# A change to a kernel

A Trainium2 kernel in raw Bass. Each change is traced through the code before it is run; then its result is given, and at the end why.

## The inputs

From the reference program:

~~~python
D_MODEL = 1024
BATCH = 1
SEQ = 256
DEPTH = 2
N_MIXERS = 2
MIX_WIDTH = 2 * D_MODEL
EPS = 1e-6
MEM_LEN = 256
MEM_HEADS = 4
MEM_WIDTH = MIX_WIDTH // 4
MEM_HEAD_DIM = MEM_WIDTH // MEM_HEADS
SSD_HEAD_DIM = 64
SSD_INNER = MIX_WIDTH - MEM_WIDTH
SSD_HEADS = SSD_INNER // SSD_HEAD_DIM
SSD_GROUPS = 4
SSD_HEADS_PER_GROUP = SSD_HEADS // SSD_GROUPS
SSD_STATE = 128
SSD_CONV = 4
SSD_CHUNK = 128
SSD_CONV_DIM = SSD_INNER + 2 * SSD_GROUPS * SSD_STATE
SSD_IN = SSD_INNER + SSD_CONV_DIM + SSD_HEADS + MEM_WIDTH
SB_HEAD_DIM = 128
SB_WIDTH = MIX_WIDTH - MEM_WIDTH
SB_HEADS = SB_WIDTH // SB_HEAD_DIM
SB_BLOCK = 128
SB_IN = 3 * SB_WIDTH + MEM_WIDTH
FFN_HIDDEN = ((-(-8 * D_MODEL // 3) + 255) // 256) * 256
N_SSD_LAYERS = (DEPTH + 1) // 2
N_SB_LAYERS = DEPTH // 2
kernel_name = "hybrid_ssd_stickbreak_memxattn_trunk"
~~~

The reference program's inputs, by name, type and shape:

~~~text
x: float32 [1, 256, 1024]
mem: float32 [1, 256, 1024]
mix_norm_g: float32 [2, 1024]
ffn_norm_g: float32 [2, 1024]
mem_norm_g: float32 [1024]
mem_w_kv: float32 [2, 1024, 1024]
mem_q_norm_g: float32 [2, 128]
mem_k_norm_g: float32 [2, 128]
ssd_w_in: float32 [1, 1024, 4632]
ssd_conv_w: float32 [1, 4, 2560]
ssd_conv_b: float32 [1, 2560]
ssd_dt_bias: float32 [1, 24]
ssd_a_log: float32 [1, 24]
ssd_d: float32 [1, 24]
ssd_norm_g: float32 [1, 1536]
ssd_w_out: float32 [1, 2048, 1024]
sb_w_in: float32 [1, 1024, 5120]
sb_q_norm_g: float32 [1, 128]
sb_k_norm_g: float32 [1, 128]
sb_w_out: float32 [1, 2048, 1024]
ffn_w_gate_up: float32 [2, 1024, 5632]
ffn_w_down: float32 [2, 2816, 1024]
~~~

## The kernel

This version passes the check below. Parts that the changes do not touch are left out, as marked.

~~~python
from contextlib import ExitStack
import concourse.bass as bass
from concourse import mybir
P = 128
SEQ, D, MEM = 256, 1024, 256
TOK = SEQ // P
KT = D // P
MIX = 2 * D
MEM_W = MIX // 4
MEM_HEADS = 4
INNER = MIX - MEM_W
GROUPS, STATE, HP = 4, 128, 64
HEADS = INNER // HP
HPG = HEADS // GROUPS
GW = INNER // GROUPS
CONV = 4
CONV_DIM = INNER + 2 * GROUPS * STATE
SB_HEADS = INNER // P
FFN = ((-(-8 * D // 3) + 255) // 256) * 256
EPS = 1e-6
FT = CONV_DIM // P
MT = MIX // P
HT = FFN // P
SCALE = float(P) ** -0.5
RING = 4
COLS = 512
UNIT_KT = 4
QM0 = INNER + CONV_DIM
DTQ = (HEADS + MEM_W) // 2
XB = INNER
IN0 = [("dtq0", QM0, DTQ), ("dtq1", QM0 + DTQ, DTQ),
       ("B", XB + INNER, COLS), ("C", XB + INNER + COLS, COLS),
       ("xs0", XB, COLS), ("xs1", XB + COLS, COLS), ("xs2", XB + 2 * COLS, COLS),
       ("km0", 0, COLS), ("vm0", MEM_W, COLS), ("km1", 0, COLS), ("vm1", MEM_W, COLS),
       ("z0", 0, COLS), ("z1", COLS, COLS), ("z2", 2 * COLS, COLS)]
IN1 = [("qm1", 3 * INNER, COLS)] + [(f"k{j}", INNER + j * COLS, COLS) for j in range(3)] + \
      [b for j in range(3) for b in ((f"q{j}", j * COLS, COLS), (f"v{j}", 2 * INNER + j * COLS, COLS))]
FFN_BLOCKS = FFN // 256
OUT0_ROWS = [12, 14, 0, 2, 4, 6, 8, 10]
OUT1_ROWS = [0, 2, 4, 6, 8, 10, 12, 14]
DOWN_ROWS = list(range(0, HT, 2))
U_IN0 = 0
U_OUT0 = U_IN0 + 2 * len(IN0)
U_FFN0 = U_OUT0 + len(OUT0_ROWS)
U_DOWN0 = U_FFN0 + 2 * FFN_BLOCKS
U_IN1 = U_DOWN0 + len(DOWN_ROWS)
U_OUT1 = U_IN1 + 2 * len(IN1)
U_FFN1 = U_OUT1 + len(OUT1_ROWS)
U_DOWN1 = U_FFN1 + 2 * FFN_BLOCKS
UNITS = U_DOWN1 + len(DOWN_ROWS)
U_SEG = 17
# ... lines 52 to 59 left out
PLAN = {u: [] for u in range(-1, UNITS)}
def _plan():
    def at(u, *steps):
        PLAN[u] += steps
    def block_end(name):
        names = [n for n, _, _ in IN0]
        if name in names:
            return U_IN0 + 2 * names.index(name) + 1
        return U_IN1 + 2 * [n for n, _, _ in IN1].index(name) + 1
    def input_transposes(u, p):
        at(u, *[("xT", p, t, h) for t in range(TOK) for h in range(2)])
# ... lines 71 to 95 left out
    at(17, ("xsn", 2, 0), ("xsn", 2, 1))
    at(17, ("hT", "km0", 0), ("hT", "km0", 1))
    gc = [(g, c) for g in range(GROUPS) for c in range(TOK)]
    for i in range(len(gc) + 2):
        if 1 <= i <= len(gc):
            at(U_SEG + i, ("seg", *gc[i - 1]))
        if i >= 2:
            g, c = gc[i - 2]
            at(U_SEG + i, ("yd", g, c))
            at(U_SEG + i, ("yo", g) if c else ("st", g))
    at(21, ("hT", "km1", 0), ("hT", "km1", 1))
    def memory_attention(l, u_scores, u_p0, u_o0, u_p1, u_o1):
        for u, (hp, t) in zip(u_scores, [(0, 0), (0, 1), (1, 0), (1, 1)]):
            at(u, ("sc", l, hp, t))
        at(u_p0, ("pT", l, 0), ("pT", l, 1))
        at(u_o0, ("mo", l, 0))
        at(u_p1, ("pT", l, 2), ("pT", l, 3))
        at(u_o1, ("mo", l, 1))
    at(26, ("gate", 0))
    memory_attention(0, (22, 23, 24, 25), 26, 27, 27, 27)
    at(27, ("gate", 1))
    at(28, *[("yT", j) for j in range(3)])
    at(29, *[("yT", j) for j in range(3, 6)])
    input_transposes(U_FFN0 - 1, 1)
    for l, u in ((0, U_FFN0), (1, U_FFN1)):
        for j in range(FFN_BLOCKS):
            at(u + 2 * j + 2, ("ffnT", l, j))
    input_transposes(U_IN1 - 1, 2)
    for n in ("qm1", "k0", "k1", "k2", "q0", "q1", "q2"):
        at(block_end(n) + 2, ("hT", n, 0), ("hT", n, 1))
    u = block_end("v0") + 1
    late = []
    for p in range(SB_HEADS // 2):
        a, b = 2 * p, 2 * p + 1
        at(u, ("z", a), ("z", b))
        at(u + 1, ("C", a), ("C", b))
        late += [(u + 2, ("O", a), ("O", b))]
        u += 2
    for step in late:
        at(*step)
    e = block_end("q2")
    memory_attention(1, (e, e, e + 2, e + 2), e + 4, e + 6, e + 7, e + 8)
    input_transposes(U_FFN1 - 1, 3)
_plan()
NO_BANK = ("gate", "silu", "seg")
USES = {s: i for i, s in enumerate(s for u in sorted(PLAN) for s in PLAN[u] if s[0] not in NO_BANK)}
NAT = {"qm0": ("hT", "qm0", 1), "B": ("xb", 0, 1), "C": ("xb", 1, 1), "xs0": ("xb", 2, 1),
       "xs1": ("xb", 3, 1), "xs2": ("xb", 4, 1), "km0": ("hT", "km0", 1), "km1": ("hT", "km1", 1)}
NAT.update({n: ("hT", n, 1) for n in ("qm1", "k0", "k1", "k2", "q0", "q1", "q2")})
NAT_ORDER = list(NAT)
HEAD_NORMS = [n for n in NAT_ORDER if n[0] in "kq"]
CONV_TILES = [12, 16, 0, 4, 8]
def trunk(nc, x, mem, mix_norm_g, ffn_norm_g, mem_norm_g, mem_w_kv, mem_q_norm_g, mem_k_norm_g,
          ssd_w_in, ssd_conv_w, ssd_conv_b, ssd_dt_bias, ssd_a_log, ssd_d, ssd_norm_g, ssd_w_out,
          sb_w_in, sb_q_norm_g, sb_k_norm_g, sb_w_out, ffn_w_gate_up, ffn_w_down, out):
    F, R, I32 = mybir.dt.float32, mybir.dt.float32r, mybir.dt.int32
    ACT, ALU, AX = mybir.ActivationFunctionType, mybir.AluOpType, mybir.AxisListType
    ctx = ExitStack()
    with ctx:
        def sb(name, shape, dt=F):
            return ctx.enter_context(nc.sbuf_tensor(name, shape, dt))
        def under(specs):
            guards = [nc.sbuf_tensor(*s) for s in specs]
            made = [g.__enter__() for g in guards]
            for g in reversed(guards):
                g.__exit__(None, None, None)
            return made
        UW = UNIT_KT * COLS
# ... lines 164 to 168 left out
        xr = sb("xr", [P, TOK, D])
# ... lines 170 to 176 left out
        ones = sb("ones", [P, P])
        ROWS_A, ROWS_B = 80 + 20 + 8, 16 + 12 + 6
        vrow = sb("vrow", [P, 3, P])
# ... lines 180 to 184 left out
        def cols(n):
            taken[0] += n
            return small[:, taken[0] - n:taken[0]]
        bias_b, alog_b, d_b = cols(HEADS), cols(HEADS), cols(HEADS)
# ... lines 189 to 203 left out
        bcT, xsT, bn, gm, xpad, xdte, seg = under(
            [("bcT", [P, 8, SEQ], F), ("xsT", [P, 4, SEQ], F), ("bn", [P, 4, P], F),
             ("gm", [P, GROUPS, 2, P], F), ("xpad", [P, 2, HPG, P], F), ("xdte", [P, GW], F),
             ("seg", [P, 2, HPG, P], F)])
# ... lines 208 to 210 left out
        zs = sb("zs", [P, TOK, INNER])
# ... lines 212 to 218 left out
        memn = zs[:, :, 0:D]
# ... lines 220 to 224 left out
        def qmT(l, h):
            return qmT0[:, h:h + 2, :] if l == 0 else hg[h // 2][:].rearrange("p (a b) t -> p a (b t)", a=2)
        acc = [[ctx.enter_context(nc.psum_tensor(f"acc{i}{j}", [P, COLS], F)) for j in range(2)]
               for i in range(2)]
        bank = [ctx.enter_context(nc.psum_tensor(f"bank{i}", [P, COLS], F)) for i in range(4)]
        cs_rows = nc.dram_tensor("cs_rows", (TOK * GROUPS, HPG * P), F, kind="Internal").ap()
        sems = {}
        def S(name):
            if name not in sems:
                sems[name] = ctx.enter_context(nc.semaphore(name))
            return sems[name]
        raw_landed = [S(f"raw_landed{i}") for i in range(RING)]
        hi_ready, lo_ready, unit_used = S("hi_ready"), S("lo_ready"), S("unit_used")
        acc_done = S("acc_done")
        acc_free = [S(f"acc_free{i}") for i in range(2)]
        bank_full = [S(f"bank_full{i}") for i in range(4)]
        bank_read = [S(f"bank_read{i}") for i in range(4)]
        def col_unit(w, c0, width, half):
            rows = w[half * UNIT_KT * P:(half + 1) * UNIT_KT * P, c0:c0 + width]
            return rows.rearrange("(t p) n -> p t n", p=P)
        def gate_up_unit(l, j, half):
            return [col_unit(ffn_w_gate_up[l], g * FFN + j * 256, 256, half) for g in range(2)]
        def row_unit(w, kt):
            return w[kt * P:(kt + 2) * P, :].rearrange("(t p) n -> p t n", p=P)
        SRC = []
# ... lines 250 to 259 left out
        LANDED = []
        for u, (src, _) in enumerate(SRC):
            LANDED.append((LANDED[u - RING] if u >= RING else 0) + 16 * (2 if isinstance(src, list) else 1))
        ENDS = {}
        for i, (name, _, width) in enumerate(IN0):
            ENDS[U_IN0 + 2 * i + 1] = ("block", A_IN0 + i, name, width)
        for i, (name, _, width) in enumerate(IN1):
# ... lines 267 to 277 left out
        def wait_acc(eng, u, j, rows_j=None):
            kind, a = ENDS[u][:2]
            if j == (3 if kind == "rows" else 1):
                eng.wait_ge(unit_used, u + 1)
            else:
                eng.wait_ge(acc_done, done_before[a] + j + 1)
        ROWS_AT = [A_OUT0, A_DOWN0, A_OUT1, A_DOWN1]
        MODE = {}
# ... lines 286 to 294 left out
        def wait_acc_read(eng, a, j):
            eng.wait_ge(acc_free[a % 2], col_free[a] - TOK + j + 1)
        def T(step):
            return bank[USES[step] % 4]
        def wait_full(eng, step):
            eng.wait_ge(bank_full[USES[step] % 4], USES[step] // 4 + 1)
        def wait_read(eng, step):
            eng.wait_ge(bank_read[USES[step] % 4], USES[step] // 4 + 1)
        def filled(step, ins):
            ins.then_inc(bank_full[USES[step] % 4], 1)
        def read(step, ins):
            ins.then_inc(bank_read[USES[step] % 4], 1)
        BLOCK_ACC = {n: A_IN0 + i for i, (n, _, _) in enumerate(IN0)}
        BLOCK_ACC.update({n: A_IN1 + i for i, (n, _, _) in enumerate(IN1)})
        def natb(name):
            return nat[NAT_ORDER.index(name) % 2]
        def each(ap, n):
            return ap.unsqueeze(2).broadcast_to([P, ap.shape[1], n])
        def whole(ap, k):
            return ap.unsqueeze(1).broadcast_to([P, k, ap.shape[1]])
        def heads_of(c, g, n=HPG, first=0):
            at = c * HEADS + g * HPG + first
            return slice(at, at + n)
        def conv_w(j, ft):
            return vcol[:, j * FT + ft:j * FT + ft + 1]
        def conv_b(ft):
            return vcol[:, 80 + ft:81 + ft]
        MIX_G = ROWS_A + ROWS_B
        XT_GAIN = [MIX_G, ROWS_A, MIX_G + KT, ROWS_A + KT, 100]
        NORM_G = ROWS_A + 16
        MQ, MK, SQ_, SK_ = ROWS_A + 28, ROWS_A + 30, ROWS_A + 32, ROWS_A + 33
        def xt_index(step):
            if step[0] == "memT":
                return 4 + 2 * step[1] + step[2]
            _, p, t, h = step
            return (0 if p == 0 else 4 + 4 * p) + 2 * t + h
        SC_ORDER = [(l, hp, t) for l in range(2) for hp in range(2) for t in range(TOK)]
        block = ctx.enter_context(nc.Block())
        @block.sync
        def _(sp):
            def small_loads():
                rows = [(0, 0, ssd_conv_w[0].rearrange("j (f p) -> (j f) p", p=P)),
                        (0, 80, ssd_conv_b[0].rearrange("(f p) -> f p", p=P)),
                        (0, 100, mem_norm_g.rearrange("(f p) -> f p", p=P)),
                        (1, 0, ffn_norm_g.rearrange("l (f p) -> (l f) p", p=P)),
                        (1, 16, ssd_norm_g[0].rearrange("(f p) -> f p", p=P)),
                        (1, 28, mem_q_norm_g), (1, 30, mem_k_norm_g), (1, 32, sb_q_norm_g), (1, 33, sb_k_norm_g)]
                for b, r, v in rows:
                    sp.dma_start(vrow[r:r + v.shape[0], b, :], v).then_inc(S("vectors_landed"), 16)
                for dst, v in ((bias_b, ssd_dt_bias), (alog_b, ssd_a_log), (d_b, ssd_d)):
                    sp.dma_start(dst, v.broadcast_to([P, HEADS])).then_inc(S("head_vectors_landed"), 16)
                for t in range(TOK):
                    sp.dma_start(memn[:, t, :], mem[0, t * P:(t + 1) * P, :]).then_inc(S("mem_landed"), 16)
            def cs_out():
                wait_read(sp, ("csT",))
                sp.dma_start(cs_rows.rearrange("k (h t) -> (k h) t", h=HPG),
                             vrow[0:TOK * HEADS, 2, :]).then_inc(S("cs_rows_written"), 16)
            def decays_in(i):
                g, c = i // TOK, i % TOK
                sp.wait_ge(S("cs_rows_written"), 16)
                if i >= 2:
                    wait_full(sp, ("yd", g - 1, c))
                k = c * GROUPS + g
                sp.dma_start(seg[:, i % 2].rearrange("p h t -> p (h t)"),
                             cs_rows[k:k + 1, :].broadcast_to([P, HPG * P])).then_inc(S(f"decays_landed{i % 2}"), 16)
            for u in range(UNITS):
                if u == 2:
                    sp.wait_ge(S("x_landed0"), 16)
                if u == RING:
                    small_loads()
                src, n = SRC[u]
                if u >= RING:
                    sp.wait_ge(unit_used, u - RING + 1)
                srcs = src if isinstance(src, list) else [src]
                dst = raw[u % RING][:, 0:n].rearrange("p (t g n) -> p t g n", t=srcs[0].shape[1], g=len(srcs))
                for g, part in enumerate(srcs):
                    sp.dma_start(dst[:, :, g, :], part).then_inc(raw_landed[u % RING], 16)
                if u == 4 + RING:
                    cs_out()
                if U_SEG <= u - RING < U_SEG + TOK * GROUPS:
                    decays_in(u - RING - U_SEG)
        @block.gpsimd
        def _(pool):
            made = [0]
            def link(ins):
                made[0] += 1
                ins.then_inc(S("pool_seq"), 1)
                pool.wait_ge(S("pool_seq"), made[0])
            link(nc.gpsimd.memset(ones[:], 1.0))
            for m, op, cm, step in ((ident, ALU.is_equal, 1, -1), (tle, ALU.is_ge, -1, 1),
                                    (tlt, ALU.is_gt, -1, 1), (tgt, ALU.is_gt, 1, -1)):
                nc.gpsimd.affine_select(out=m[:], in_=ones[:], compare_op=op, fill=0.0, base=0,
                                        pattern=[[step, P]], channel_multiplier=cm).then_inc(S("masks"), 1)
            nc.gpsimd.memset(xpad[:].rearrange("p c h n -> p (c h n)"), 0.0).then_inc(S("xpad_clear"), 1)
            pool.wait_ge(S("xpad_clear"), 1)
            def scan_inputs(g, c):
                if g == 0 and c == 0:
                    for j in range(3):
                        for t in range(TOK):
                            wait_read(pool, ("xsn", j, t))
                    pool.wait_ge(S("dtdte"), 1)
                if g:
                    wait_full(pool, ("yd", g - 1, c))
                xg = y[:, c, g * GW:(g + 1) * GW].rearrange("p (j e n) -> p j e n", e=2, n=HP)
                xp = xpad[:, c].rearrange("p (j e) n -> p j e n", e=2)
                dg = dt[:, heads_of(c, g)].rearrange("p (j e) -> p j e", e=2)
                for e in range(2):
                    last = nc.gpsimd.tensor_tensor(xp[:, :, e, e * HP:(e + 1) * HP], xg[:, :, e, :],
                                                   each(dg[:, :, e], HP), ALU.mult)
                last.then_inc(S("xpad"), 1)
                if c == 0:
                    if g:
                        wait_full(pool, ("st", g - 1))
                    nc.gpsimd.tensor_tensor(xdte[:].rearrange("p (h n) -> p h n", n=HP),
                                            y[:, 0, g * GW:(g + 1) * GW].rearrange("p (h n) -> p h n", n=HP),
                                            each(dte[:, heads_of(0, g)], HP), ALU.mult).then_inc(S("xdte"), 1)
                pool.wait_ge(S("xpad"), 2 * g + c + 1)
                pool.wait_ge(S("xdte"), g + 1)
                yg = y[:, c, g * GW:(g + 1) * GW].rearrange("p (h n) -> p h n", n=HP)
                nc.gpsimd.tensor_tensor(yg, yg, each(d_b[:, heads_of(0, g)], HP), ALU.mult).then_inc(S("skip"), 1)
            def diag_mask(buf, s):
                v = buf[:, s].rearrange("p (b t) -> p b t", t=P)[:, 0:3:2, :]
                return nc.gpsimd.tensor_tensor(v, v, whole(tlt[:], 2), ALU.mult)
            for u in range(-1, UNITS):
                for step in PLAN[u]:
                    kind = step[0]
                    if kind == "seg":
                        scan_inputs(step[1], step[2])
                    elif kind == "yo":
                        g = step[1]
                        wait_read(pool, ("yd", g, 1))
                        wait_read(pool, step)
                        yg = y[:, 1, g * GW:(g + 1) * GW]
                        nc.gpsimd.tensor_tensor(yg, yg, yoff[:], ALU.add).then_inc(S("y_whole"), 1)
                    elif kind == "z":
                        wait_read(pool, step)
                        diag_mask(spb, step[1] % 2).then_inc(S("sp_masked"), 1)
                    elif kind == "C":
                        pool.wait_ge(S("w_exp"), step[1] + 1)
                        diag_mask(lsb, step[1] % 4).then_inc(S("w_masked"), 1)
        @block.scalar
        def _(act):
            made = [0]
            def link(ins):
                made[0] += 1
                ins.then_inc(S("act_seq"), 1)
                act.wait_ge(S("act_seq"), made[0])
            def f(out_, in_, func=ACT.Copy, **k):
                return nc.scalar.activation(out_, in_, func, **k)
            act.dma_start(vrow[0:16, 2, :], mix_norm_g.rearrange("l (f p) -> (l f) p", p=P)).then_inc(S("gain_landed"), 16)
            for t in range(TOK):
                act.dma_start(xr[:, t, :], x[0, t * P:(t + 1) * P, :]).then_inc(S(f"x_landed{t}"), 16)
            act.preload_act_table_set("natural_log_exp_and_others")
            split_at = [0]
            def split_to(u):
                while split_at[0] < min(u, UNITS):
                    v = split_at[0]
                    n = SRC[v][1]
                    act.wait_ge(raw_landed[v % RING], LANDED[v])
                    f(hi[v % RING][:, 0:n], raw[v % RING][:, 0:n]).then_inc(hi_ready, 1)
                    split_at[0] += 1
            ssq_sums = [0]
            def sum_squares(p, src):
                i = ssq_sums[0]
                for t in range(TOK):
                    f(sq[:], src[:, t, :], ACT.Square, accum_out=ssq_x[:, t:t + 1]).then_inc(S("x_ssq"), 1)
                    act.wait_ge(S("x_ssq"), TOK * i + t + 1)
                ssq_sums[0] += 1
# ... lines 463 to 499 left out
            def dt_scan():
                act.wait_ge(S("dt_biased"), 1)
                link(f(dta, dtv, ACT.Abs))
                link(f(dta, dta, ACT.Exp, scale=-1.0))
                f(dta, dta, ACT.Ln, bias=1.0).then_inc(S("dt_log"), 1)
                act.wait_ge(S("head_vectors_landed"), 48)
                f(alog_b, alog_b, ACT.Exp).then_inc(S("dt_log"), 1)
            def step_xT(step):
                i = xt_index(step)
                mem_ = step[0] == "memT"
                t, h = step[-2:]
                dst = (mT_hi if mem_ else aT_hi)[:, 4 * h:4 * h + 4, t * P:(t + 1) * P]
                act.wait_ge(S("hg"), i + 1)
                f(dst, hg[i % 2][:]).then_inc(S("aT_hi"), 1)
            def conv_first(i, h):
                step, n = ("xb", i, h), 2 * i + h
                ft = CONV_TILES[i] + 2 * h
                wait_full(act, step)
                if n >= 2:
                    act.wait_ge(S("conv_silu"), n - 1)
                for q in range(2):
                    last = f(conv[n % 2][:, q, :], T(step)[:, q * SEQ:(q + 1) * SEQ], ACT.Identity,
                             scale=conv_w(3, ft + q), bias=conv_b(ft + q))
                last.then_inc(S("conv_first"), 1)
            def conv_silu(i, h):
                wait_read(act, ("xb", i, h))
                if i >= 3 and h == 0:
                    wait_full(act, ("xsn", i - 3, 1))
                dst = bcT[:, 4 * i + 2 * h:4 * i + 2 * h + 2, :] if i < 2 else xsT[:, 2 * h:2 * h + 2, :]
                f(dst, conv[h][:], ACT.Silu).then_inc(S("conv_silu"), 1)
            def steps(step):
                kind = step[0]
                if kind in ("xT", "memT"):
                    step_xT(step)
                elif kind == "cs":
                    wait_read(act, step)
                    f(dte, dte, ACT.Exp).then_inc(S("cs_exp"), 1)
                    f(ecs, cs[:, HEADS:2 * HEADS], ACT.Exp).then_inc(S("cs_exp"), 1)
                elif kind == "hT":
                    _, name, h = step
# ... lines 540 to 562 left out
                elif kind == "seg":
                    i = 2 * step[1] + step[2]
                    act.wait_ge(S("seg_diff"), i + 1)
                    s = seg[:, i % 2].rearrange("p h l -> p (h l)")
                    f(s, s, ACT.Exp).then_inc(S("seg_exp"), 1)
                elif kind == "st":
                    g = step[1]
                    wait_full(act, step)
                    if g:
                        wait_full(act, ("yo", g - 1))
                    read(step, f(state[:], T(step)[:, 0:GW]))
                elif kind == "gate":
                    half = step[1]
                    s = slice(0, 2 * COLS) if half == 0 else slice(2 * COLS, INNER)
                    for t in range(TOK):
                        f(zs[:, t, s], zs[:, t, s], ACT.Silu).then_inc(S("z_silu"), 1)
                    for g in (2 * half, 2 * half + 1):
                        act.wait_ge(S("gated"), g + 1)
                        for t in range(TOK):
                            at = 4 * half + 2 * t + g % 2
                            f(sq[:, 0:GW], y[:, t, g * GW:(g + 1) * GW], ACT.Square,
                              accum_out=ssqy[:, at:at + 1]).then_inc(S("y_ssq"), 1)
                            act.wait_ge(S("y_ssq"), TOK * g + t + 1)
                elif kind == "yT":
                    j = step[1]
                    wait_full(act, step)
# ... lines 589 to 603 left out
                elif kind == "pT":
                    _, l, h = step
                    wait_full(act, step)
                    if h >= 2:
                        wait_full(act, ("mo", l, 0))
                    read(step, f(pmT[l][:, h % 2].rearrange("p m t -> p (m t)"), T(step)[:]))
                elif kind == "mo":
# ... lines 611 to 640 left out
            for u in range(-1, UNITS):
                if ("xT", 0, 0, 0) in PLAN[u] or u in ENDS and ENDS[u][0] == "rows":
                    if u == UNITS - 1:
                        break
                    for t in range(TOK):
                        split_to(u + 2 + t)
                        for step in PLAN[u]:
                            if step[0] == "xT" and step[2] == t:
                                steps(step)
                    split_to(u + 4)
                    if u == -1:
                        for t in range(TOK):
                            act.wait_ge(S(f"x_landed{t}"), 16)
                        sum_squares(0, xr)
                    else:
                        i = ENDS[u][2]
                        act.wait_ge(S("x_added"), 4 * (i + 1))
                        sum_squares(i + 1, xr)
                    if u in (U_FFN0 - 1, U_FFN1 - 1):
                        act.preload_act_table_set("silu_and_others")
                    continue
                split_to(u + 3)
                if u in ENDS:
                    kind, a = ENDS[u][:2]
                    if kind == "block":
                        end_block(u, a, *ENDS[u][2:])
                        if ENDS[u][2] == "dtq0":
                            dt_scan()
                    elif kind == "ffn":
                        l, j = ENDS[u][2:]
                        if j == 0:
                            act.wait_ge(S("rstd"), 3 + 2 * l)
                        for t in range(TOK):
                            wait_acc(act, u, t)
                            f(sg[:, j % 2, t, :], acc[a % 2][t][:, 0:256], ACT.Silu,
                              scale=rstd_x[2 * l + 1][:, t:t + 1]).then_inc(S("gate_silu"), 1)
                for step in PLAN[u]:
                    steps(step)
                if u == 3:
                    act.wait_ge(S("mem_landed"), 32)
                    sum_squares(4, memn)
            for t in range(TOK):
                for h in range(2):
                    act.wait_ge(S("x_added"), 13 + 2 * t + h)
                    c = slice(h * COLS, (h + 1) * COLS)
                    act.dma_start(out[0, t * P:(t + 1) * P, c], xr[:, t, c]).then_inc(S("out_written"), 16)
            act.wait_ge(S("out_written"), 64)
        @block.vector
        def _(dve):
            made = [0]
            def link(ins):
                made[0] += 1
                ins.then_inc(S("dve_seq"), 1)
                dve.wait_ge(S("dve_seq"), made[0])
            v = nc.vector
            split_at = [0]
            def split_to(u):
                while split_at[0] < min(u, UNITS):
                    w = split_at[0]
                    n = SRC[w][1]
                    dve.wait_ge(hi_ready, w + 1)
                    v.tensor_tensor(lo[w % RING][:, 0:n], raw[w % RING][:, 0:n],
                                    hi[w % RING][:, 0:n].bitcast(F), ALU.subtract).then_inc(lo_ready, 1)
                    split_at[0] += 1
            def rsqrt(dst, ssq, n, count, done, nth):
                a, h, t = v8[:, 0:n], h8[:, 0:n], t8[:, 0:n]
                link(v.tensor_scalar(a, ssq, 1.0 / count, EPS, ALU.mult, ALU.add))
# ... lines 708 to 718 left out
            def row_norm(p, i):
                dve.wait_ge(S("x_ssq"), TOK * i)
                rsqrt(rstd_x[p], ssq_x, 2, D, S("rstd"), i)
            def input_tile(first):
# ... lines 723 to 729 left out
                for h, step in enumerate(halves):
                    sl = (slice(None), slice(4 * h, 4 * h + 4), slice(t * P, (t + 1) * P))
                    dve.wait_ge(S("aT_hi"), xt_index(step) + 1)
                    read(step, v.tensor_tensor((mT_lo if mem_ else aT_lo)[sl], hg[h][:],
                                               (mT_hi if mem_ else aT_hi)[sl].bitcast(F), ALU.subtract))
            def steps(step):
                kind = step[0]
                if kind == "par" and step[1] == 0:
# ... lines 738 to 748 left out
                elif kind == "cs":
# ... lines 750 to 752 left out
                    dve.wait_ge(S("cs_exp"), 2)
                    v.tensor_tensor(dte, dte, dt[:, 0:HEADS], ALU.mult).then_inc(S("dtdte"), 1)
                elif kind == "xb":
                    _, i, h = step
# ... lines 757 to 804 left out
                elif kind == "gate":
                    half = step[1]
                    dve.wait_ge(S("z_silu"), TOK * (half + 1))
                    dve.wait_ge(S("y_whole"), 2 * half + 2)
                    for g in (2 * half, 2 * half + 1):
                        s = slice(g * GW, (g + 1) * GW)
                        v.tensor_tensor(y[:, :, s], y[:, :, s], zs[:, :, s], ALU.mult).then_inc(S("gated"), 1)
                    dve.wait_ge(S("y_ssq"), TOK * 2 * (half + 1))
                    ryh = ry[:, 4 * half:4 * half + 4]
                    rsqrt(ryh, ssqy[:, 4 * half:4 * half + 4], 4, GW, S("y_rstd"), half + 1)
# ... lines 815 to 838 left out
                elif kind == "mo":
                    _, l, hp = step
                    dve.wait_ge(S("mo_hi"), 2 * l + hp + 1)
                    s = slice(12 + 2 * hp, 14 + 2 * hp)
                    read(step, v.tensor_tensor(oT_lo[l][:, s, :].rearrange("p h t -> p (h t)"), T(step)[:],
# ... lines 844 to 871 left out
            def head_norm(name):
                i = HEAD_NORMS.index(name)
                dve.wait_ge(S("squares"), i + 1)
                link(v.reduce_sum(ssq8, sq[:].rearrange("p (h n) -> p h n", n=P), axis=AX.X))
                rsqrt(r8, ssq8, 8, P, S("head_rstd"), i + 1)
                b = natb(name)[:].rearrange("p t (h n) -> p (t h) n", n=P)
                v.tensor_tensor(b, b, each(r8, P), ALU.mult).then_inc(S("nat_normed"), 1)
            for u in range(-1, UNITS):
                rows = u in ENDS and ENDS[u][0] == "rows"
                if u == -1 or rows:
# ... lines 882 to 885 left out
                    for t in range(TOK):
                        for h in range(2 if rows else 0):
                            wait_acc(dve, u, 2 * t + h)
                            xs_ = xr[:, t, h * COLS:(h + 1) * COLS]
                            v.tensor_tensor(xs_, acc[(ENDS[u][1] + t) % 2][h][:], xs_,
                                            ALU.add).then_inc(S("x_added"), 1)
                        split_to(u + 2 + t)
                        if u < UNITS - 1:
                            input_tile(("xT", i, t, 0))
                    if u < UNITS - 1:
                        split_to(u + 4)
                        row_norm(i, i + 2 if i else 1)
                    continue
                split_to(u + 3)
                if u in ENDS:
                    kind, a = ENDS[u][:2]
                    name = ENDS[u][2]
                    if kind == "block" and name == "dtq0":
                        dve.wait_ge(S("head_vectors_landed"), 48)
                        for t in range(TOK):
                            wait_acc_read(dve, a, t)
                        b2 = dtv.rearrange("p (t h) -> p t h", t=TOK)
                        v.tensor_tensor(b2, b2, whole(bias_b, TOK), ALU.add).then_inc(S("dt_biased"), 1)
                        dve.wait_ge(S("dt_log"), 2)
                        link(v.scalar_tensor_tensor(dt, dtv, 0.0, dta, ALU.max, ALU.add))
                        v.scalar_tensor_tensor(da.rearrange("p (t h) -> p t h", t=TOK),
                                               dt.rearrange("p (t h) -> p t h", t=TOK), -1.0,
                                               whole(alog_b, TOK), ALU.mult, ALU.mult).then_inc(S("da"), 1)
                    elif kind == "block" and (name in HEAD_NORMS or name == "dtq1"):
                        head_norm("qm0" if name == "dtq1" else name)
                    elif kind == "ffn":
                        l, j = ENDS[u][2:]
                        n = FFN_BLOCKS * l + j
                        if j >= 2:
                            wait_full(dve, ("ffnT", l, j - 2))
                        for t in range(TOK):
                            dve.wait_ge(S("gate_silu"), TOK * n + t + 1)
                            v.scalar_tensor_tensor(un[:, j % 2, t, :], acc[a % 2][t][:, 256:512],
                                                   rstd_x[2 * l + 1][:, t:t + 1], sg[:, j % 2, t, :],
                                                   ALU.mult, ALU.mult).then_inc(acc_free[a % 2], 1)
                for step in PLAN[u]:
                    steps(step)
                if u == 3:
                    row_norm(4, 2)
        @block.tensor
        def _(pe):
            mm = nc.tensor.matmul
            def begin(step):
                i = USES[step]
                if i >= 4:
                    pe.wait_ge(bank_read[i % 4], i // 4)
                return bank[i % 4]
            def tr(dst, src):
                return nc.tensor.transpose(dst, src, ident[:])
            def products(ps, stat_hi, stat_lo, mov_hi, mov_lo, first, last):
                mm(ps, stat_hi, mov_lo, start=first, stop=False)
                mm(ps, stat_hi, mov_hi, start=False, stop=False)
                return mm(ps, stat_lo, mov_hi, start=False, stop=last)
            def wait_acc_free(a, j):
                b = a - 2
                if b < 0:
                    return
                if b in MODE:
                    _, i, t = MODE[b]
                    pe.wait_ge(S("x_added"), 4 * i + 2 * t + j + 1)
                else:
                    wait_acc_read(pe, b, j)
            def col_products(u, a, half, t, width, act_hi, act_lo):
                s = u % RING
                pe.wait_ge(lo_ready, u + 1)
                if half == 0:
                    wait_acc_free(a, t)
                for k in range(UNIT_KT):
                    kt = half * UNIT_KT + k
                    tt, w = slice(t * P, (t + 1) * P), slice(k * width, (k + 1) * width)
                    last = products(acc[a % 2][t][:, 0:width], act_hi[:, kt, tt], act_lo[:, kt, tt],
                                    hi[s][:, w], lo[s][:, w], kt == 0, kt == KT - 1)
                return last
# ... lines 964 to 976 left out
            def steps(step):
# ... lines 978 to 981 left out
                if kind == "par" and step[1] == 0:
                    pe.wait_ge(S("gain_landed"), 16)
                    pe.wait_ge(S("masks"), 4)
                    last = nc.tensor.transpose(b[:, 0:16], vrow[0:16, 2, :], ident[0:16, 0:16])
                elif kind == "par":
                    pe.wait_ge(S("vectors_landed"), 144)
                    pe.wait_ge(S("masks"), 4)
                    nc.tensor.transpose(b[:, 0:ROWS_A], vrow[0:ROWS_A, 0, :], ident[0:ROWS_A, 0:ROWS_A])
                    last = nc.tensor.transpose(b[:, P:P + ROWS_B], vrow[0:ROWS_B, 1, :], ident[0:ROWS_B, 0:ROWS_B])
                elif kind == "xT":
                    _, p, t, h = step
                    if p == 0:
                        pe.wait_ge(S(f"x_landed{t}"), 16)
                    else:
                        pe.wait_ge(S("x_added"), 4 * (p - 1) + 2 * t + h + 1)
                    for k in range(4):
                        last = tr(b[:, k * P:(k + 1) * P], xr[:, t, (4 * h + k) * P:(4 * h + k + 1) * P])
                elif kind == "memT":
                    _, t, h = step
                    pe.wait_ge(S("mem_landed"), 32)
                    for k in range(4):
                        last = tr(b[:, k * P:(k + 1) * P], memn[:, t, (4 * h + k) * P:(4 * h + k + 1) * P])
                elif kind == "cs":
                    pe.wait_ge(S("da"), 1)
                    mm(b[:, 0:2 * HEADS], tle[:], da, start=True, stop=True)
                    last = mm(b[:, 2 * HEADS:3 * HEADS], ones[:], da[:, 0:HEADS], start=True, stop=True)
                elif kind == "csT":
# ... lines 1009 to 1017 left out
                elif kind == "xb":
                    _, i, h = step
                    name = ["B", "C", "xs0", "xs1", "xs2"][i]
                    wait_acc_read_all(BLOCK_ACC[name])
                    for q in range(2):
                        for t in range(TOK):
# ... lines 1024 to 1067 left out
                elif kind == "sc":
                    _, l, hp, t = step
                    for h in range(2):
                        wait_read(pe, ("hT", f"km{l}", h))
                        wait_read(pe, ("hT", f"qm{l}", h))
                    for h in range(2):
                        hh = 2 * hp + h
# ... lines 1075 to 1083 left out
                elif kind == "mo":
                    _, l, hp = step
                    wait_acc_read_all(BLOCK_ACC[f"vm{l}"])
                    for h in range(2):
                        wait_read(pe, ("pT", l, 2 * hp + h))
                    for h in range(2):
                        c0 = (2 * hp + h) * P
# ... lines 1091 to 1099 left out
                elif kind == "z":
                    h = step[1]
                    for n in ("k", "q"):
                        wait_read(pe, ("hT", f"{n}{h // 4}", h % 4 // 2))
                    mm(b[:, 0:SEQ], kT[:, h, 0:P], qT[:, h, :], start=True, stop=True)
                    last = mm(b[:, SEQ:SEQ + P], kT[:, h, P:SEQ], qT[:, h, P:SEQ], start=True, stop=True)
# ... lines 1106 to 1112 left out
                elif kind == "O":
# ... lines 1114 to 1116 left out
                    if h % 4 == 0:
                        wait_acc_read_all(BLOCK_ACC[f"v{h // 4}"])
                    mm(b[:, 0:SEQ], vn[:, 0, h * P:(h + 1) * P], w[:, 0:SEQ], start=True, stop=False)
                    last = mm(b[:, P:SEQ], vn[:, 1, h * P:(h + 1) * P], w[:, SEQ:SEQ + P], start=False, stop=True)
                filled(step, last)
            def wait_acc_read_all(a):
                for t in range(TOK):
                    wait_acc_read(pe, a, t)
            def inputs_ready(p, t):
                for h in range(2):
                    wait_read(pe, ("memT", t, h) if p == 4 else ("xT", p, t, h))
            def column_phase(u0, a0, p, widths, memory=()):
                for i, width in enumerate(widths):
                    u, a = u0 + 2 * i, a0 + i
                    operand = (mT_hi, mT_lo) if i in memory else (aT_hi, aT_lo)
                    if i == 0:
                        inputs_ready(p, 0)
                        col_products(u, a, 0, 0, width, *operand)
                        for h in range(2):
                            steps(("xT", p, 1, h))
                        col_products(u + 1, a, 1, 0, width, *operand).then_inc(acc_done, 1)
                        inputs_ready(p, 1)
                        col_products(u, a, 0, 1, width, *operand).then_inc(unit_used, 1)
                        for step in PLAN[u]:
                            steps(step)
                        col_products(u + 1, a, 1, 1, width, *operand).then_inc(unit_used, 1)
                        for step in PLAN[u + 1]:
                            steps(step)
                        continue
                    if memory and i == min(memory):
                        for t in range(TOK):
                            inputs_ready(4, t)
                    for half in range(2):
                        last = col_products(u + half, a, half, 0, width, *operand)
                        if half == 1:
                            last.then_inc(acc_done, 1)
                        col_products(u + half, a, half, 1, width, *operand).then_inc(unit_used, 1)
                        for step in PLAN[u + half]:
                            steps(step)
            def row_phase(u0, a0, p, rows, needs, act_hi, act_lo):
                def part(i, t):
                    return row_products(u0 + i, a0, rows[i], t, i == 0, i == len(rows) - 1, act_hi, act_lo)
                n = len(rows)
                for i in range(n - 2):
                    for step in needs(rows[i]):
                        wait_read(pe, step)
                    part(i, 0)
                    part(i, 1).then_inc(unit_used, 1)
                    for step in PLAN[u0 + i]:
                        steps(step)
                for i in (n - 2, n - 1):
                    for step in needs(rows[i]):
                        wait_read(pe, step)
                    part(i, 0)
                part(n - 2, 1).then_inc(unit_used, 1)
                for h in range(2 if p else 0):
                    steps(("xT", p, 0, h))
                part(n - 1, 1).then_inc(unit_used, 1)
            for step in PLAN[-1]:
                if step[:1] + step[2:3] != ("xT", 1):
                    steps(step)
            column_phase(U_IN0, A_IN0, 0, [b[2] for b in IN0], [i for i, b in enumerate(IN0) if b[0][1:2] == "m"])
            row_phase(U_OUT0, A_OUT0, 1, OUT0_ROWS,
                      lambda kt: [("mo", 0, (kt - 12) // 2)] if kt >= 12 else [("yT", kt // 2)], oT_hi0, oT_lo0)
            column_phase(U_FFN0, A_FFN0, 1, [COLS] * FFN_BLOCKS)
            row_phase(U_DOWN0, A_DOWN0, 2, DOWN_ROWS, lambda kt: [("ffnT", 0, kt // 2)], uT_hi, uT_lo)
            column_phase(U_IN1, A_IN1, 2, [b[2] for b in IN1])
            row_phase(U_OUT1, A_OUT1, 3, OUT1_ROWS,
                      lambda kt: [("mo", 1, (kt - 12) // 2)] if kt >= 12 else [("O", kt), ("O", kt + 1)],
                      oT_hi1, oT_lo1)
            column_phase(U_FFN1, A_FFN1, 3, [COLS] * FFN_BLOCKS)
            row_phase(U_DOWN1, A_DOWN1, None, DOWN_ROWS, lambda kt: [("ffnT", 1, kt // 2)], uT_hi, uT_lo)
_INS = ["x", "mem", "mix_norm_g", "ffn_norm_g", "mem_norm_g", "mem_w_kv", "mem_q_norm_g", "mem_k_norm_g",
        "ssd_w_in", "ssd_conv_w", "ssd_conv_b", "ssd_dt_bias", "ssd_a_log", "ssd_d", "ssd_norm_g", "ssd_w_out",
        "sb_w_in", "sb_q_norm_g", "sb_k_norm_g", "sb_w_out", "ffn_w_gate_up", "ffn_w_down"]
def kernel(**inputs):
# ... lines 1193 to 1197 left out
    for name in _INS:
        a = np.ascontiguousarray(inputs[name])
        arrays[f"in_{name}"] = a
        args.append(nc.dram_tensor(f"in_{name}", a.shape, mybir.dt.from_np(a.dtype), kind="ExternalInput").ap())
    out = nc.dram_tensor("out", (1, SEQ, D), mybir.dt.float32, kind="ExternalOutput").ap()
# ... lines 1203 to 1205 left out
~~~

## The check

Each version is built for the chip and then run in the instruction-level simulator with its race detector on. The run must end, and the outputs must be finite and agree with the reference within bounds. A version can fail by a data race, a semaphore race, a deadlock, NaN or inf, wrong values, a read of memory that it has not written, or a refusal by the build. The simulator fills memory that was never written with NaN and refuses most reads of bytes that still belong to an earlier tile. The race detector takes semaphore waits and drains, with what follows from them, as order. Queue order serves between TensorE's matmuls and transposes, except in the row-tile case below; on another engine it does not order a compute instruction's write after an earlier compute instruction's read, whatever the distance. It also counts as data races, when nothing orders them, two engines on one PSUM bank and 32-partition quadrant, reads included; two matmuls from different row tiles of one tiling mode into one bank and quadrant; and two Pool instructions in which different Q7 cores both read or both write the same 16 partitions, the cores being counted from each operand's start partition. A wait on an engine's compute instruction covers its earlier compute instructions. Most reads of SBUF or PSUM bytes last written under another tensor's name are refused, padding included.

## Change 1, to the kernel above

~~~diff
--- before.py
+++ after.py
@@ -36,7 +36,7 @@
 IN1 = [("qm1", 3 * INNER, COLS)] + [(f"k{j}", INNER + j * COLS, COLS) for j in range(3)] + \
       [b for j in range(3) for b in ((f"q{j}", j * COLS, COLS), (f"v{j}", 2 * INNER + j * COLS, COLS))]
 FFN_BLOCKS = FFN // 256
-OUT0_ROWS = [12, 14, 0, 2, 4, 6, 8, 10]
+OUT0_ROWS = [12, 0, 14, 2, 4, 6, 8, 10]
 OUT1_ROWS = [0, 2, 4, 6, 8, 10, 12, 14]
 DOWN_ROWS = list(range(0, HT, 2))
 U_IN0 = 0
@@ -103,19 +103,19 @@
             g, c = gc[i - 2]
             at(U_SEG + i, ("yd", g, c))
             at(U_SEG + i, ("yo", g) if c else ("st", g))
-    at(21, ("hT", "km1", 0), ("hT", "km1", 1))
-    def memory_attention(l, u_scores, u_p0, u_o0, u_p1, u_o1):
+    def memory_attention(l, u_scores, u_p, u_o):
         for u, (hp, t) in zip(u_scores, [(0, 0), (0, 1), (1, 0), (1, 1)]):
             at(u, ("sc", l, hp, t))
-        at(u_p0, ("pT", l, 0), ("pT", l, 1))
-        at(u_o0, ("mo", l, 0))
-        at(u_p1, ("pT", l, 2), ("pT", l, 3))
-        at(u_o1, ("mo", l, 1))
+        for hp in range(2):
+            for h in (2 * hp, 2 * hp + 1):
+                at(u_p[h], ("pT", l, h))
+            at(u_o[hp], ("mo", l, hp))
+    memory_attention(0, (21, 22, 23, 24), (23, 24, 26, 27), (26, 28))
     at(26, ("gate", 0))
-    memory_attention(0, (22, 23, 24, 25), 26, 27, 27, 27)
-    at(27, ("gate", 1))
-    at(28, *[("yT", j) for j in range(3)])
+    at(27, ("yT", 0), ("yT", 1), ("gate", 1))
+    at(28, ("yT", 2))
     at(29, *[("yT", j) for j in range(3, 6)])
+    at(30, ("hT", "km1", 0), ("hT", "km1", 1))
     input_transposes(U_FFN0 - 1, 1)
     for l, u in ((0, U_FFN0), (1, U_FFN1)):
         for j in range(FFN_BLOCKS):
@@ -134,10 +134,11 @@
     for step in late:
         at(*step)
     e = block_end("q2")
-    memory_attention(1, (e, e, e + 2, e + 2), e + 4, e + 6, e + 7, e + 8)
+    memory_attention(1, (e, e, e + 2, e + 2), (e + 4, e + 4, e + 7, e + 7), (e + 6, e + 8))
     input_transposes(U_FFN1 - 1, 3)
 _plan()
 NO_BANK = ("gate", "silu", "seg")
+EARLY = ("seg",)
 USES = {s: i for i, s in enumerate(s for u in sorted(PLAN) for s in PLAN[u] if s[0] not in NO_BANK)}
 NAT = {"qm0": ("hT", "qm0", 1), "B": ("xb", 0, 1), "C": ("xb", 1, 1), "xs0": ("xb", 2, 1),
        "xs1": ("xb", 3, 1), "xs2": ("xb", 4, 1), "km0": ("hT", "km0", 1), "km1": ("hT", "km1", 1)}
@@ -332,19 +333,10 @@
         block = ctx.enter_context(nc.Block())
         @block.sync
         def _(sp):
-            def small_loads():
-                rows = [(0, 0, ssd_conv_w[0].rearrange("j (f p) -> (j f) p", p=P)),
-                        (0, 80, ssd_conv_b[0].rearrange("(f p) -> f p", p=P)),
-                        (0, 100, mem_norm_g.rearrange("(f p) -> f p", p=P)),
-                        (1, 0, ffn_norm_g.rearrange("l (f p) -> (l f) p", p=P)),
-                        (1, 16, ssd_norm_g[0].rearrange("(f p) -> f p", p=P)),
-                        (1, 28, mem_q_norm_g), (1, 30, mem_k_norm_g), (1, 32, sb_q_norm_g), (1, 33, sb_k_norm_g)]
-                for b, r, v in rows:
-                    sp.dma_start(vrow[r:r + v.shape[0], b, :], v).then_inc(S("vectors_landed"), 16)
-                for dst, v in ((bias_b, ssd_dt_bias), (alog_b, ssd_a_log), (d_b, ssd_d)):
-                    sp.dma_start(dst, v.broadcast_to([P, HEADS])).then_inc(S("head_vectors_landed"), 16)
-                for t in range(TOK):
-                    sp.dma_start(memn[:, t, :], mem[0, t * P:(t + 1) * P, :]).then_inc(S("mem_landed"), 16)
+            def x_in(t):
+                for h in range(2):
+                    c = slice(h * COLS, (h + 1) * COLS)
+                    sp.dma_start(xr[:, t, c], x[0, t * P:(t + 1) * P, c]).then_inc(S(f"x_landed{t}{h}"), 16)
             def cs_out():
                 wait_read(sp, ("csT",))
                 sp.dma_start(cs_rows.rearrange("k (h t) -> (k h) t", h=HPG),
@@ -358,10 +350,11 @@
                 sp.dma_start(seg[:, i % 2].rearrange("p h t -> p (h t)"),
                              cs_rows[k:k + 1, :].broadcast_to([P, HPG * P])).then_inc(S(f"decays_landed{i % 2}"), 16)
             for u in range(UNITS):
-                if u == 2:
-                    sp.wait_ge(S("x_landed0"), 16)
+                if u in (0, 2):
+                    x_in(u // 2)
                 if u == RING:
-                    small_loads()
+                    for t in range(TOK):
+                        sp.dma_start(memn[:, t, :], mem[0, t * P:(t + 1) * P, :]).then_inc(S("mem_landed"), 16)
                 src, n = SRC[u]
                 if u >= RING:
                     sp.wait_ge(unit_used, u - RING + 1)
@@ -375,16 +368,22 @@
                     decays_in(u - RING - U_SEG)
         @block.gpsimd
         def _(pool):
-            made = [0]
-            def link(ins):
-                made[0] += 1
-                ins.then_inc(S("pool_seq"), 1)
-                pool.wait_ge(S("pool_seq"), made[0])
-            link(nc.gpsimd.memset(ones[:], 1.0))
+            nc.gpsimd.memset(ones[:], 1.0).then_inc(S("ones_made"), 1)
+            pool.wait_ge(S("ones_made"), 1)
             for m, op, cm, step in ((ident, ALU.is_equal, 1, -1), (tle, ALU.is_ge, -1, 1),
                                     (tlt, ALU.is_gt, -1, 1), (tgt, ALU.is_gt, 1, -1)):
                 nc.gpsimd.affine_select(out=m[:], in_=ones[:], compare_op=op, fill=0.0, base=0,
                                         pattern=[[step, P]], channel_multiplier=cm).then_inc(S("masks"), 1)
+            rows = [(0, 0, ssd_conv_w[0].rearrange("j (f p) -> (j f) p", p=P)),
+                    (0, 80, ssd_conv_b[0].rearrange("(f p) -> f p", p=P)),
+                    (0, 100, mem_norm_g.rearrange("(f p) -> f p", p=P)),
+                    (1, 0, ffn_norm_g.rearrange("l (f p) -> (l f) p", p=P)),
+                    (1, 16, ssd_norm_g[0].rearrange("(f p) -> f p", p=P)),
+                    (1, 28, mem_q_norm_g), (1, 30, mem_k_norm_g), (1, 32, sb_q_norm_g), (1, 33, sb_k_norm_g)]
+            for b, r, v in rows:
+                pool.dma_start(vrow[r:r + v.shape[0], b, :], v).then_inc(S("vectors_landed"), 16)
+            for dst, v in ((bias_b, ssd_dt_bias), (alog_b, ssd_a_log), (d_b, ssd_d)):
+                pool.dma_start(dst, v.broadcast_to([P, HEADS])).then_inc(S("head_vectors_landed"), 16)
             nc.gpsimd.memset(xpad[:].rearrange("p c h n -> p (c h n)"), 0.0).then_inc(S("xpad_clear"), 1)
             pool.wait_ge(S("xpad_clear"), 1)
             def scan_inputs(g, c):
@@ -442,8 +441,6 @@
             def f(out_, in_, func=ACT.Copy, **k):
                 return nc.scalar.activation(out_, in_, func, **k)
             act.dma_start(vrow[0:16, 2, :], mix_norm_g.rearrange("l (f p) -> (l f) p", p=P)).then_inc(S("gain_landed"), 16)
-            for t in range(TOK):
-                act.dma_start(xr[:, t, :], x[0, t * P:(t + 1) * P, :]).then_inc(S(f"x_landed{t}"), 16)
             act.preload_act_table_set("natural_log_exp_and_others")
             split_at = [0]
             def split_to(u):
@@ -650,7 +647,8 @@
                     split_to(u + 4)
                     if u == -1:
                         for t in range(TOK):
-                            act.wait_ge(S(f"x_landed{t}"), 16)
+                            for h in range(2):
+                                act.wait_ge(S(f"x_landed{t}{h}"), 16)
                         sum_squares(0, xr)
                     else:
                         i = ENDS[u][2]
@@ -660,6 +658,9 @@
                         act.preload_act_table_set("silu_and_others")
                     continue
                 split_to(u + 3)
+                for step in PLAN[u]:
+                    if step[0] in EARLY:
+                        steps(step)
                 if u in ENDS:
                     kind, a = ENDS[u][:2]
                     if kind == "block":
@@ -675,7 +676,8 @@
                             f(sg[:, j % 2, t, :], acc[a % 2][t][:, 0:256], ACT.Silu,
                               scale=rstd_x[2 * l + 1][:, t:t + 1]).then_inc(S("gate_silu"), 1)
                 for step in PLAN[u]:
-                    steps(step)
+                    if step[0] not in EARLY:
+                        steps(step)
                 if u == 3:
                     act.wait_ge(S("mem_landed"), 32)
                     sum_squares(4, memn)
@@ -897,6 +899,9 @@
                         row_norm(i, i + 2 if i else 1)
                     continue
                 split_to(u + 3)
+                for step in PLAN[u]:
+                    if step[0] in EARLY:
+                        steps(step)
                 if u in ENDS:
                     kind, a = ENDS[u][:2]
                     name = ENDS[u][2]
@@ -924,7 +929,8 @@
                                                    rstd_x[2 * l + 1][:, t:t + 1], sg[:, j % 2, t, :],
                                                    ALU.mult, ALU.mult).then_inc(acc_free[a % 2], 1)
                 for step in PLAN[u]:
-                    steps(step)
+                    if step[0] not in EARLY:
+                        steps(step)
                 if u == 3:
                     row_norm(4, 2)
         @block.tensor
@@ -991,7 +997,7 @@
                 elif kind == "xT":
                     _, p, t, h = step
                     if p == 0:
-                        pe.wait_ge(S(f"x_landed{t}"), 16)
+                        pe.wait_ge(S(f"x_landed{t}{h}"), 16)
                     else:
                         pe.wait_ge(S("x_added"), 4 * (p - 1) + 2 * t + h + 1)
                     for k in range(4):
@@ -1172,9 +1178,15 @@
                 for h in range(2 if p else 0):
                     steps(("xT", p, 0, h))
                 part(n - 1, 1).then_inc(unit_used, 1)
+            def keep_warm(n):
+                for _ in range(n):
+                    mm(bank[3][:, 0:P], ones[:], ones[:], start=True, stop=True)
+            pe.wait_ge(S("ones_made"), 1)
+            keep_warm(12)
             for step in PLAN[-1]:
                 if step[:1] + step[2:3] != ("xT", 1):
                     steps(step)
+            keep_warm(10)
             column_phase(U_IN0, A_IN0, 0, [b[2] for b in IN0], [i for i, b in enumerate(IN0) if b[0][1:2] == "m"])
             row_phase(U_OUT0, A_OUT0, 1, OUT0_ROWS,
                       lambda kt: [("mo", 0, (kt - 12) // 2)] if kt >= 12 else [("yT", kt // 2)], oT_hi0, oT_lo0)
~~~

### Trace

1. The hunks, in order.
 - `OUT0_ROWS` becomes [12, 0, 14, 2, 4, 6, 8, 10]: order of the row products in units 28..35.
 - `_plan`: `hT km1` goes from unit 21 to 30. `memory_attention` takes one unit per `pT` and one per `mo`. Layer 0 scores are at 21..24, `pT` at 23, 24, 26, 27 and `mo` at 26, 28. `yT` 0 and 1 go to 27, ahead of gate 1. The bank numbers in `USES` shift with this.
 - Layer 1 call rewritten. `EARLY = ("seg",)` added.
 - Sync: `small_loads` and the `x_landed0` wait are removed; `x_in` at u = 0 and 2 loads halves of `xr` with `x_landed{t}{h}`; the `mem` loads stay at u = RING.
 - Pool: `link` replaced by `ones_made`; nine `vrow` loads and three head-vector loads added.
 - Scalar: x loads removed, four waits in place of two, `seg` moved before the block end.
 - Vector: `seg` moved likewise.
 - Tensor: `xT` waits per half; `keep_warm(12)` and `keep_warm(10)` write `bank[3][:, 0:P]`.

2. Row order. Does every row product find its operand planned on TensorE? Unit 28 has row 12 and needs `mo(0,0)`, planned at 26. Unit 29 has row 0: `yT 0`, at 27. Unit 30 has row 14: `mo(0,1)`, at 28. Unit 31 has row 2: `yT 1`, at 27. Unit 32 has row 4: `yT 2`, at 28. Units 33, 34 and 35 have rows 6, 8 and 10: `yT` 3, 4, 5, at 29. `row_phase` runs `PLAN[u0 + i]` for i = 0..5, units 28..33, so 28, 29 and 30 are all visited. The first and last flags come from `i == 0` and `i == len(rows) - 1`, so start and stop do not follow the row number. Closed.

3. Softmax plan for layer 0. PLAN[23] holds `sc(0,1,0)` and then `pT(0,0)`, whose scores are at 21 and 22. `pT(0,1)` is at 24. PLAN[26] holds `yd(3,1)`, `yo(3)`, `mo(0,0)`, `pT(0,2)`, `gate 0`. Can `pT(0,2)` overwrite `pmT[0][:, 0]` before `mo(0,0)` has read it? `if h >= 2: wait_full(act, ("mo", l, 0))` stands before the copy, and the loop over hp places `mo` ahead of `pT 2` in the list, so this wait is not on a later TensorE step. The scores for hp = 1 are at 23 and 24, before 26. `vm0` ends at unit 17, before `mo`. The probability buffers and count waits of `sc` and `pT` are in left-out lines of `steps`; the earlier plan kept all four score steps before the first `pT`, so four results could already live together.

4. Layer 1. Old units: `pT` 0 and 1 at e+4, `mo 0` at e+6, `pT` 2 and 3 at e+7, `mo 1` at e+8. The new tuples give the same units. The appends for distinct units keep their order. No change.

5. `yT` before gate 1. Do `yT` 0 and 1 need data of gate 1? Each covers two 128-column tiles (`kt // 2`), so columns 0..511. Gate 0 covers groups 0 and 1, columns 0..767, and `yT 2` (512..767) falls inside too. Gate 1 covers groups 2 and 3, columns 768..1535, and multiplies only there. z0 and z1 end at units 23 and 25, before gate 0 at 26; z2 ends at 27, handled before the steps of 27. `y_whole >= 4` for gate 1 follows from `yo(3)` at 26. The TensorE wait of `yT` is in left-out lines. The printed `rsqrt(ryh, ..., S("y_rstd"), half + 1)` counts per half, and nothing printed ties `yT 0` to the second half.

6. `hT km1` at 30. Does something reuse its `nat` slot before? `NAT_ORDER` has km0 at 6, km1 at 7, qm1 at 8, k0 at 9. Slot 1 is next taken by k0, in the layer 1 input phase that starts at unit 58 (28 + 8 + 22 = 58 with 11 FFN blocks). Layer 1 scores wait with `wait_read(pe, ("hT", f"km{l}", h))`. No other `hT` lies between 21 and 30, so the relative order of the `hT` steps is unchanged. Unit 30 is not the `rows` end (35), so Scalar and Vector both reach its steps. Whether a left-out buffer lies over these bytes is not shown.

7. Bank ring. `begin` waits for the read of the use four places earlier, and `USES` is built from the same PLAN that every engine walks in order, so a moved step changes its bank on all sides alike. Can TensorE sit in PLAN[27] waiting for a read that its consumers postpone? The consumers need the products of unit 27, whose `unit_used` increment is issued before PLAN[27], and then take the steps in list order. No cycle in the printed lines.

8. `EARLY`. At Vector u = 18 + i, `seg` i needs its decays. `decays_in(i)` is issued after the load of unit 21 + i, which waits for `unit_used` of 18 + i, meaning unit 17 + i = u - 1 is done. For i >= 2 it waits for `yd` i - 2, in PLAN[17 + i] = PLAN[u - 1]. Trip i = 0: u = 18, needs unit 17. Middle i = 3: u = 21, needs unit 20 and `yd` 1 in PLAN[20]. Last i = 7: u = 25, needs unit 24 and `yd` 5 in PLAN[24]. Every reader at u - 1 precedes `seg` at u in both loops, so skipping ahead of the block end introduces no wait on that block end. When u is odd, TensorE in unit u - 1 frees its accumulator from the block ended at u - 4, already processed. Scalar waits `seg_diff`, which Vector raises in its own early step. `seg` uses no bank (`NO_BANK`). No deadlock here.

9. x loads. Four semaphores get 16 each. TensorE waits `x_landed{t}{h}` before reading columns 4h..4h+3 of 128, exactly half h. Scalar waits all four before squaring `xr`. The first Vector write of `xr` comes after row products, downstream of TensorE's reads. The removed wait on `x_landed0` in Sync paced loads only; raw ring slots 0..3 are fresh.

10. Vector loads on Pool. Counts stay 9 × 16 = 144 and 3 × 16 = 48, matching `wait_ge(..., 144)` and the 48 waits. Rows used are 0..107 of block 0 and 0..33 of block 1; block 2 keeps its Scalar load, so the destinations are disjoint. None of these casts. The Trainium skill ("DMA: Bandwidth & Descriptors") states that descriptors pipeline without order and only the full increment means landed; the waits are for full totals. Pool reads `d_b` after `dtdte`, which follows Vector's 48 wait.

11. `ones` and warm-up. `ones` is memset and then `ones_made` is awaited by Pool and TensorE. Each warm-up writes 128 fp32 columns, inside a bank, from legal SBUF fp32 operands. Does `keep_warm(10)` hit a bank being read? Unit -1 skips the t = 1 transposes on TensorE. With `par 0` and four `xT` there, index 3 is a t = 1 transpose, issued later in `column_phase`, whether `par 0` comes first or last. Only if two `par` steps stood in PLAN[-1] would bank 3 be live; that part of `_plan` is left out. The Trainium skill ("TensorE: Matmul & The Clock Gate") says matmuls complete in program order, so the later transpose overwrites the warm-up values before `bank_full[3]` rises.

12. Weighing. No certain fault appears. The riskiest new access is the second warm-up write to `bank[3]`, closed by `if step[:1] + step[2:3] != ("xT", 1)`, which defers the t = 1 use of that bank. Left over are hidden waits of `yT`/`pT` and buffers possibly laid over the longer-lived `km1` data. The forecast is a pass, with a race as the most likely alternative.

Verdict before the run: it passes the check (chance of passing: 77 in 100).

### Result

The version failed with a data race.

~~~text
RaceCondition: Single-core race (core 0)
READ(zs) without proper synchronization with prior op WRITE(zs) which is Activation instruction #152, but this READ is only synchronized with Activation instructions through #150.
Prior Instruction I-850 : ACT Activation wait:S[acc_done]>=14 out=[dt.float32@zs_set+1024:[[3072, 128], [1, 512]]] in=[dt.float32@acc10_set:[[512, 128], [1, 512]], 0, dt.float32@small_set+362:[[480, 128], [1, 1]], 0] func=ActivationFunctionType.Copy  update:S[acc_free1]++1
Current Instruction I-862 : ACT Activation out=[dt.float32@zs_set+1024:[[3072, 128], [1, 512]]] in=[dt.float32@zs_set+1024:[[3072, 128], [1, 512]], 0, 1, 0] func=ActivationFunctionType.Silu  update:S[z_silu]++1
~~~

## Trying a fix

The message pairs two ScalarE instructions on `zs` from column 1024, t = 0. I-850, Activation #152, is the z2 copy in unit 27: it waits `acc_done` >= 14 and raises `acc_free1`. I-862 is gate 1's Silu; its engine has waited only through #150, likely gate 0's last Square, with the unit's hi split between. Formerly PLAN[27] ran `pT` 2 and 3, then `mo(0,1)`, before gate 1. TensorE awaited the `pT` reads, issued after the z2 copies, so a wait for `mo` covered them. The change moved `mo(0,1)` to 28, leaving `pT(0,3)`, `yT` 0 and `yT` 1, none of which needs an activation after the copy. ScalarE must await its z copies. `wait_acc_read` for both token halves does this without moving steps. Gate 0 relies likewise on the `st`/`yo`/`mo` chain, so it gets the same wait for z1.

~~~diff
--- before.py
+++ after.py
@@ -572,4 +572,5 @@
                     half = step[1]
                     s = slice(0, 2 * COLS) if half == 0 else slice(2 * COLS, INNER)
+                    wait_acc_read(act, BLOCK_ACC[f"z{half + 1}"], TOK - 1)
                     for t in range(TOK):
                         f(zs[:, t, s], zs[:, t, s], ACT.Silu).then_inc(S("z_silu"), 1)
~~~

The z2 copies raise `acc_free1` once per t, so the wait for the second count covers both before gate 1 reads `zs`; the z1 wait covers z0 too. Both counts come from activations already issued, so no deadlock arises, and later increments follow in FFN blocks. The main risk is a second fault that this one hid: the left-out `yT` lines, the later `hT km1`, or another ordering that `mo(0,1)` used to supply. Chance of passing: 77 in 100.

The patched version passed the check.

The run confirms that the waits on the z copies clear the race; no chip ran the version. It cures the fault and keeps the moved steps. Gate 1's first `Silu` now also awaits the t = 1 copy. The gate 0 wait was not tested alone, and the printed `wait_full` on `mo(0,0)` in `pT(0,2)` likely held that order already. "So a wait for `mo` covered them" guesses at ScalarE's left-out `mo` lines. The patch rests on left-out lines too: those that fill `col_free`, and `end_block`, which makes the z copies.

## Why change 1 failed

On ScalarE, issue order alone does not put a read after the engine's own earlier write: such a read needs a wait or a drain that covers the write. This rests on the check's rule, under which waits, drains and what follows from them count as order. The `gate` branch issued its `Silu` with no wait of its own, so it leaned on a round trip through TensorE that the moved steps had supplied, likely closed by a ScalarE wait in left-out lines.

The Trainium skill ("VectorE: DVE Perf Modes") reports stale same-engine reads between consecutive instructions, and that one intervening DVE op removed them. Several ScalarE instructions stand between here, so harm on a chip is unclear.

The trace in hindsight. Step 5 went wrong. It said "z2 ends at 27, handled before the steps of 27" and took issue order for completion. It tested the columns of `yT` and the `y_whole` count, but not the ScalarE read in `f(zs[:, t, s], zs[:, t, s], ACT.Silu)`. Asking what made ScalarE wait for its own `z2` copies would have left, in the printed lines, `wait_full` on `pT(0,3)`, `mo(0,0)`, `yT 0` and `yT 1`, whose TensorE work does not visibly depend on them.

Step 6 also miscounts: 28 + 8 + 22 = 58 is `U_DOWN0`. Eleven down rows follow, so `U_IN1` is 69. Its conclusion about the `nat` slot stands. Step 12 ranked the warm-up write to `bank[3]` as the riskiest access. That write is still in the patched version, which passed.

To carry over. When a change moves a cross-engine step away from in front of a same-engine reader, check whether that step's round trip was the only wait covering the engine's own earlier write. Here that means every `gate` read of `zs` against the block copy that fills it.
